# A change to a kernel

A Trainium2 kernel in Tile for eight cores. Each change is traced through the code before it is run; then its result is given, and at the end why.

## The inputs

From the reference program:

~~~python
D_MODEL = 1024
BATCH = 1
SEQ = 128
DEPTH = 2
DEC_BATCH = 1
DEC_SEQ = 512
PAST_LEN = 128
GRID_W = 64
SC_WIDTH = D_MODEL // 2
SC_KERNEL = 3
N_HEADS = 8
QK_DIM = 64
V_DIM = 2 * QK_DIM
ATTN_WIDTH = N_HEADS * V_DIM
CF_WIDTH = D_MODEL // 2
CF_KERNEL = 31
D_FF = 4 * D_MODEL
N_BRANCH = 3
Q_BLOCK = 128
ROPE_BASE = 10000.0
EPS = 1e-6
IN_SIZES = (SC_WIDTH, SC_WIDTH, SC_WIDTH,
            N_HEADS * 2 * QK_DIM, N_HEADS * 2 * QK_DIM, ATTN_WIDTH,
            2 * CF_WIDTH, D_MODEL, D_MODEL, D_MODEL)
IN_COLS = 3 * SC_WIDTH + 2 * N_HEADS * 2 * QK_DIM + ATTN_WIDTH + 2 * CF_WIDTH + N_BRANCH * D_MODEL
kernel_name = "hybrid_diff_flow_gated_branches_step"
_drawn_inputs = setup_float32
def setup_float32(seed: int = 0) -> dict:
    key = jax.random.key(0)
    ks = jax.random.split(key, 40)
    def nrm(i, shape, scale):
        return jax.random.normal(ks[i], shape, jnp.float32) * scale
    def gain(i, shape):
        return 1.0 + 0.05 * jax.random.normal(ks[i], shape, jnp.float32)
    D, L = D_MODEL, DEPTH
    return {
        "x_prompt": nrm(0, (BATCH, SEQ, D), 1.0),
        "x_sample": nrm(1, (DEC_BATCH, DEC_SEQ, D), 1.0),
        "cache_k": nrm(2, (DEC_BATCH, L, PAST_LEN, N_HEADS, 2, QK_DIM), 1.0),
        "cache_v": nrm(3, (DEC_BATCH, L, PAST_LEN, N_HEADS, V_DIM), 1.0),
        "c": nrm(4, (DEC_BATCH, D), 1.0),
        "c_ctx": nrm(5, (D,), 1.0),
        "w_mod": nrm(6, (L, D, 6 * D), 0.5 * D ** -0.5),
        "b_mod": nrm(7, (L, 6 * D), 0.02),
        "g_pre_mix": gain(8, (L, D)),
        "g_post_mix": gain(9, (L, D)),
        "g_pre_mlp": gain(10, (L, D)),
        "g_post_mlp": gain(11, (L, D)),
        "w_in": nrm(12, (L, D, IN_COLS), D ** -0.5),
        "sc_conv_w": nrm(13, (L, SC_KERNEL, SC_WIDTH), SC_KERNEL ** -0.5),
        "sc_w_out": nrm(14, (L, SC_WIDTH, D), SC_WIDTH ** -0.5),
        "lam_q1": nrm(15, (L, QK_DIM), 0.1),
        "lam_k1": nrm(16, (L, QK_DIM), 0.1),
        "lam_q2": nrm(17, (L, QK_DIM), 0.1),
        "lam_k2": nrm(18, (L, QK_DIM), 0.1),
        "subln_g": gain(19, (L, V_DIM)),
        "attn_w_out": nrm(20, (L, ATTN_WIDTH, D), ATTN_WIDTH ** -0.5),
        "cf_conv_w": nrm(21, (L, CF_KERNEL, CF_WIDTH), CF_KERNEL ** -0.5),
        "cf_conv_b": nrm(22, (L, CF_WIDTH), 0.02),
        "cf_ln_g": gain(23, (L, CF_WIDTH)),
        "cf_ln_b": nrm(24, (L, CF_WIDTH), 0.02),
        "cf_w_out": nrm(25, (L, CF_WIDTH, D), CF_WIDTH ** -0.5),
        "cf_b_out": nrm(26, (L, D), 0.02),
        "w_o": nrm(27, (L, D, D), D ** -0.5),
        "w_ff1": nrm(28, (L, D, D_FF), D ** -0.5),
        "w_ff2": nrm(29, (L, D_FF, D), D_FF ** -0.5),
    }
def setup_float32(seed=0):
    import zlib
    import numpy as np
    out = dict(_drawn_inputs(seed))
    spreads = {}
    factors = {'g_post_mlp': 3.016,
     'lam_q1': 7.766,
     'lam_k1': 8.0,
     'lam_q2': 26.003,
     'lam_k2': 6.938,
     'subln_g': 24.623,
     'cf_conv_b': 8.0,
     'cf_ln_g': 27.529,
     'cf_ln_b': 64.0,
     'cf_b_out': 47.271,
     'g_post_mix': 2.789}
    for name, (base, spread) in spreads.items():
        noise = np.random.default_rng([zlib.crc32(name.encode()), seed]).standard_normal(out[name].shape)
        drawn = base * np.exp(spread * noise) if base else spread * noise
        out[name] = __import__('jax').numpy.asarray(drawn.astype(out[name].dtype))
    for name, factor in factors.items():
        out[name] = (out[name] * factor).astype(out[name].dtype)
    return out
def setup_inputs():
    return {k: jnp.asarray(v).astype(jnp.bfloat16) for k, v in setup_float32(0).items()}
~~~

## The kernel

This version passes the check below. Parts that the changes do not touch are left out, as marked.

~~~python
import contextlib
import math
import ml_dtypes
import numpy as np
import concourse.bass as bass
from concourse import mybir
BF = mybir.dt.bfloat16
F32 = mybir.dt.float32
ACT = mybir.ActivationFunctionType
ALU = mybir.AluOpType
AX = mybir.AxisListType
ENG = mybir.EngineType
GROUPS = [list(range(8))]
EPS = 1e-6
def input_shard_spec():
    return {}
def _tables():
    pos = np.arange(512)
    row, col = pos // 64, pos % 64
    inv = 10000.0 ** (-np.arange(16, dtype=np.float64) / 16)
    cos = np.zeros((128, 512), np.float32)
    sin = np.zeros((128, 512), np.float32)
# ... lines 23 to 34 left out
def kernel(tc, ins, outs):
    with contextlib.ExitStack() as ctx:
        _body(tc, ins, outs, ctx)
def _body(tc, ins, outs, ctx):
# ... lines 39 to 44 left out
    ap_ = ctx.enter_context(tc.sbuf_pool(name="acts", bufs=1))
# ... lines 46 to 49 left out
    def bank(b, name, dtype=F32):
        return pP.tile([128, 512 if dtype == F32 else 1024], dtype, name=name, tag=f"b{b}{dtype}", offset=2048 * b)
    def bank2(b, name):
        return pP.tile([128, 1024], F32, name=name, tag=f"bb{b}", offset=2048 * b)
    turn = {"f": 0, "n": 0}
    def psF(name, dtype=F32):
        if turn["n"] == 1:
            return bank(6, name, dtype)
        ring = (6, 7) if turn["n"] == 0 else (6, 0, 1, 2)
        turn["f"] = (turn["f"] + 1) % len(ring)
        return bank(ring[turn["f"]], name, dtype)
    def pair(b, name):
        return [bank(b, name), bank(b + 1, name)]
    def mm(out, lhsT, rhs, start, stop):
        return nc.tensor.matmul(out, lhsT=lhsT, rhs=rhs, start=start, stop=stop)
    def half(t, h):
        return t[h][:, 0:320].rearrange("p (d t) -> p d t", t=80)
    def after(dma, inst):
        tc.add_manual_dep(dma.ins, inst.ins.name, mybir.DependencyInfo(mybir.DependencyClass.Sync, mybir.DependencyReason.DATA), reason="pace the loads")
    cst = cp.tile([128, 1472], BF, name="cst")
# ... lines 70 to 72 left out
    vec = cp.tile([80, 128], BF, name="vec")
# ... lines 74 to 76 left out
    xo = ap_.tile([80, 1024], BF, name="xo")
    nc.sync.dma_start(out=xo[0:64, :], in_=ins["x_sample"][0][bass.ds(pid * 64, 64), :])
    nc.sync.dma_start(out=xo[64:80, :], in_=ins["x_prompt"][0][bass.ds(pid * 16, 16), :])
    wmA = wp_.tile([128, 8, 256], BF, name="wmA", tag="wattn")
    nc.sync.dma_start(out=wmA[:], in_=wm[0].rearrange("(k p) c -> p k c", p=128)[:, :, bass.ds(pid * 256, 256)])
    bm = cp.tile([96, 128], BF, name="bm")
# ... lines 83 to 85 left out
    lamv = cp.tile([1, 4, 128], BF, name="lamv")
    for i, n in enumerate(("lam_q1", "lam_k1", "lam_q2", "lam_k2")):
        g.dma_start(out=lamv[0:1, i, :], in_=ins[n].rearrange("(a l) d -> a (l d)", a=1))
    W = {}
    def kp(w):
        return w.rearrange("(k p) c -> p k c", p=128)
    def small_loads():
        for c0 in (0, 64):
            nc.sync.dma_start(out=sv[0:62, c0:c0 + 64], in_=ins["cf_conv_w"].rearrange("l t c -> (l t) c")[:, bass.ds(pid * 64, 64)])
            nc.sync.dma_start(out=sv[62:68, c0:c0 + 64], in_=ins["sc_conv_w"].rearrange("l t c -> (l t) c")[:, bass.ds(pid * 64, 64)])
            nc.sync.dma_start(out=sv[68:70, c0:c0 + 64], in_=ins["cf_conv_b"][:, bass.ds(pid * 64, 64)])
            nc.sync.dma_start(out=sv[70:86, c0:c0 + 64], in_=ins["cf_ln_g"].rearrange("l (r c) -> (l r) c", c=64))
            nc.sync.dma_start(out=sv[86:102, c0:c0 + 64], in_=ins["cf_ln_b"].rearrange("l (r c) -> (l r) c", c=64))
        nc.sync.dma_start(out=sv[102:104, :], in_=ins["subln_g"][:, :])
        nc.sync.dma_start(out=cfb[0:1, :, :], in_=ins["cf_b_out"].rearrange("(a l) d -> a l d", a=1))
        nc.sync.dma_start(out=cst[:, 448:1472], in_=table[:, 448:1472])
    def load_win(l, between=None):
        wi = kp(ins["w_in"][l])
        qkv = wp_.tile([128, 8, 3, 128], BF, name="wqkv")
# ... lines 105 to 109 left out
        ct = wp_.tile([128, 8, 5, 64], BF, name="wct")
        for slot, off in ((3, 1024), (4, 5120), (1, 512), (2, 4608), (0, 0)):
            r.append(nc.sync.dma_start(out=ct[:, :, slot, :], in_=wi[:, :, bass.ds(pid * 64 + off, 64)]))
        gt = wp_.tile([128, 8, 384], BF, name="wgt")
# ... lines 114 to 117 left out
    def load_cache(l):
        ck = wp_.tile([128, 128], BF, name="ck")
        r = [nc.sync.dma_start(out=ck[:], in_=ins["cache_k"][0, l].rearrange("t h c d -> t (h c d)")[:, bass.ds(pid * 128, 128)])]
        vall = wp_.tile([128, 5, 128], BF, name="vall")
        r.append(nc.sync.dma_start(out=vall[:, 0, :], in_=ins["cache_v"][0, l].rearrange("t h e -> t (h e)")[:, bass.ds(pid * 128, 128)]))
        W["ck"], W["vall"] = ck, vall
        return r
    def load_mid(l):
        aw = wp_.tile([128, 8, 1024], BF, name="wattn")
        sc = wp_.tile([128, 4, 1024], BF, name="wsc")
        cf = wp_.tile([128, 4, 1024], BF, name="wcf")
        wo = wp_.tile([128, 8, 1024], BF, name="wo")
        r = [nc.sync.dma_start(out=aw[:], in_=kp(ins["attn_w_out"][l])),
             nc.sync.dma_start(out=sc[:], in_=kp(ins["sc_w_out"][l])),
             nc.sync.dma_start(out=cf[:], in_=kp(ins["cf_w_out"][l])),
             nc.sync.dma_start(out=wo[:], in_=kp(ins["w_o"][l]))]
        W["aw"], W["sc"], W["cf"], W["wo"] = aw, sc, cf, wo
        return r
    def load_ff(l):
        f1 = wp_.tile([128, 8, 512], BF, name="wff1")
        f2 = wp_.tile([128, 4, 1024], BF, name="wff2")
        r = [nc.sync.dma_start(out=f1[:], in_=kp(ins["w_ff1"][l])[:, :, bass.ds(pid * 512, 512)]),
             nc.sync.dma_start(out=f2[:], in_=kp(ins["w_ff2"][l][bass.ds(pid * 512, 512), :]))]
        W["f1"], W["f2"] = f1, f2
        return r
    def const(name, shape, val, dt=F32):
        t = cp.tile(shape, dt, name=name)
        v.memset(t[:], val)
        return t
# ... lines 147 to 151 left out
    mhalf = const("mhalf", [128, 2], -0.5)
    ones32 = const("ones32", [128, 128], 1.0)
    warm_src = const("warm_src", [128, 512], 0.0, BF)
    cfs = cp.tile([128, 544], BF, name="cfs")
    cfp = cp.tile([128, 160], BF, name="cfp")
    scs = cp.tile([128, 516], BF, name="scs")
    scp = cp.tile([128, 132], BF, name="scp")
    sv = cp.tile([104, 128], BF, name="sv")
    cfb = cp.tile([128, 2, 1024], BF, name="cfb")
    for t in (cfs, cfp, scs, scp, sv, cfb):
        v.memset(t[:], 0.0)
    def warm(n, cols=512):
        t = bank(0, "warm")
        for _ in range(n):
            mm(t[:, 0:cols], ones[:], warm_src[:, 0:cols], True, True)
    dum = sp.tile([128, 1], F32, name="dum")
# ... lines 168 to 170 left out
    cv = cp.tile([128, 16], F32, name="cv")
    v.tensor_copy(cv[:], pv[:, 0:16])
    cth = cp.tile([128, 16], F32, name="cth")
    s.activation(cth[:], cv[:], ACT.Tanh, scale=0.5)
    cT = cp.tile([128, 2, 8], BF, name="cT")
    csil = cp.tile([128, 16], F32, name="csil")
    v.scalar_tensor_tensor(csil[:], cth[:], 1.0, cv[:], ALU.add, ALU.mult)
    v.tensor_scalar(cT[:].rearrange("p a k -> p (a k)"), csil[:], 0.5, None, ALU.mult)
    def mod_mm(pm, w, t, t_out):
        for k in range(8):
            mm(pm[:, t_out * 2:t_out * 2 + 2], w[:, k, t * 128:t * 128 + 128], cT[:, :, k], k == 0, k == 7)
    def send(stream, ops, kind):
        res = []
        with tc.collective(replica_groups=GROUPS, shared_outs=[o for o, _, _ in ops], sems=len(ops), stream=stream) as cc:
            incs = []
            for i, (o, a, pat) in enumerate(ops):
                incs.append(cc.remote_dma_broadcast_einops(o, a, remote_sem=cc.sems[i], **{kind: pat}))
            for i, (o, a, pat) in enumerate(ops):
                res.append(cc.wait_inc(cc.sems[i], incs[i], acquire=[o]))
        return res
    xres = ap_.tile([128, 8, 80], F32, name="xres")
    for hf in range(2):
# ... lines 193 to 198 left out
    vT = cp.tile([128, 80], F32, name="vT")
# ... lines 200 to 203 left out
    mownA = ap_.tile([128, 4], F32, name="mownA")
# ... lines 205 to 207 left out
    bT = cp.tile([128, 2, 48], F32, name="bT")
    v.tensor_copy(bT[:].rearrange("p l k -> p (l k)"), pb[:, 0:96])
    mallA = ap_.tile([128, 8, 4], F32, name="mallA")
    send("m", [(mallA[:], mownA[:], "R p f -> S p R f")], "repeat")
    sqt = ap_.tile([128, 8, 80], BF, name="sqt")
    def stat_mm(pr, k0, k1):
        for k in range(k0, k1):
            mm(pr[0:80, 0:1], sqt[:, k, :], n1024[:], k == 0, k == 7)
    def rstd_a(pr, eps):
        va = sp.tile([80, 1], F32, name="va")
        v.tensor_scalar(va[:], pr[0:80, 0:1], eps, None, ALU.add)
        return va
    def rstd_b(pr, va):
        rs = sp.tile([80, 1], BF, name="rs")
        g.tensor_tensor(rs[:], va[:], mhalf[0:80, 0:1], ALU.pow)
        mm(pr[:, 128:208], rs[:].broadcast_to([80, 128]), ident[0:80, 0:80], True, True)
        rb = sp.tile([128, 80], BF, name="rb")
        s.activation(rb[:], pr[:, 128:208], ACT.Copy)
        return rb
    def bc(rb):
        return rb[:].unsqueeze(1).broadcast_to([128, 4, 80])
    def post_norm_add(pt, gain, eps, ready=None, out=None):
        pg = ap_.tile([128, 8, 80], BF, name="pg", tag="mt")
        pr = psF("pr")
# ... lines 232 to 237 left out
        for h in range(2):
            hs = slice(h * 4, h * 4 + 4)
            if h == 1:
                va = rstd_a(pr, eps)
                warm(2)
            v.tensor_tensor(pg[:, hs], half(pt, h), gain[:, hs], ALU.mult)
        rb = rstd_b(pr, va)
        warm(3)
        for h in range(2):
            hs = slice(h * 4, h * 4 + 4)
            v.tensor_tensor(pg[:, hs], pg[:, hs], bc(rb), ALU.mult)
        for h in range(2):
            hs = slice(h * 4, h * 4 + 4)
            v.tensor_tensor((xres if out is None else out)[:, hs], xres[:, hs], pg[:, hs], ALU.add)
    def pre_norm(S, H):
        pr = psF("pr2")
        xS = ap_.tile([128, 8, 80], BF, name="xS")
        for h in range(2):
            hs = slice(h * 4, h * 4 + 4)
            s.activation(sqt[:, hs], xres[:, hs], ACT.Square)
            stat_mm(pr, h * 4, h * 4 + 4)
        rb = None
        if S is not None:
            for h in range(2):
                hs = slice(h * 4, h * 4 + 4)
                v.tensor_tensor(xS[:, hs], xres[:, hs], S[:, hs], ALU.mult)
        va = rstd_a(pr, EPS)
        if S is not None:
            warm(2)
        rb = rstd_b(pr, va)
        if S is not None:
            warm(6)
        return rb, xS
    def pre_out(rb, xS, H):
        out = []
        for h in range(2):
            hs = slice(h * 4, h * 4 + 4)
            ho = ap_.tile([128, 4, 80], BF, name="hown", tag=f"hown{h}")
            v.tensor_tensor(xS[:, hs], xS[:, hs], bc(rb), ALU.mult)
            i = v.tensor_tensor(ho[:], xS[:, hs], H[:, hs], ALU.add)
            out += [ho[:, 0:2, :], ho[:, 2:4, :]]
        return out, i
    pre = {}
    def prep_sums():
        xb = ap_.tile([128, 8, 80], BF, name="xbf")
        sx = ap_.tile([128, 8, 80], BF, name="sxs", tag="xt")
        v.tensor_copy(xb[:], xres[:])
        s.activation(sx[:], xres[:], ACT.Square)
        pre["xb"], pre["sx"] = xb, sx
    def prep_mm(b):
        pr = bank(b, "prA")
        for k in range(8):
            mm(pr[0:80, 0:1], pre["sx"][:, k, :], n1024[:], k == 0, k == 7)
        ac = pre["ac"] = ap_.tile([80, 1], F32, name="ac")
        v.tensor_scalar(ac[:], pr[0:80, 0:1], EPS, None, ALU.add)
    def prep_fin(S):
        xs = ap_.tile([128, 8, 80], BF, name="xs2", tag="xS")
        v.tensor_tensor(xs[:], pre["xb"][:], S[:], ALU.mult)
        pre["xs"] = xs
    def fuse(key, G, S, dep):
        R = cp.tile([128, 8, 3], BF, name=f"fr{key}")
        after(g.memset(R[:, :, 0:1], 1.0 / 1024), dep)
        sq = cp.tile([128, 8, 2], F32, name=f"fq{key}")
        after(g.tensor_tensor(sq[:], G, G, ALU.mult), dep)
        after(g.tensor_scalar(R[:, :, 1:3], sq[:], 1.0 / 1024, None, ALU.mult), dep)
        U = cp.tile([128, 8, 2], BF, name=f"fu{key}")
        after(g.tensor_scalar(U[:], G, 1.0 / 512, None, ALU.mult), dep)
        GS = cp.tile([128, 8, 2], F32, name=f"fg{key}")
        after(g.tensor_tensor(GS[:], G, S, ALU.mult), dep)
        t = ap_.tile([128, 8, 80], BF, name="gs", tag="on")
# ... lines 308 to 310 left out
    def double_norm(pt, gain, H, ready=None):
        xb, xs, ac = pre["xb"], pre["xs"], pre["ac"]
        R, U, GS = pre["fuse"]
        ps_ = ap_.tile([128, 8, 80], BF, name="ps_", tag="xt")
        u = ap_.tile([128, 8, 80], BF, name="u", tag="vTs")
        pr, prb = bank(6, "pr"), bank(7, "prb")
        hs = [slice(0, 4), slice(4, 8)]
        for h in range(2):
            if ready is not None:
                ready(h)
            s.activation(sqt[:, hs[h]], half(pt, h), ACT.Square)
            for k in range(h * 4, h * 4 + 4):
                mm(pr[0:80, 0:3], sqt[:, k, :], R[:, k, :], k == 0, k == 7)
            v.tensor_tensor(u[:, hs[h]], half(pt, h), xb[:, hs[h]], ALU.mult)
        for k in range(8):
            mm(prb[0:80, 0:2], u[:, k, :], U[:, k, :], k == 0, k == 7)
        va = rstd_a(pr, EPS)
        sq = sp.tile([80, 1], F32, name="sq")
        kinds = ((slice(0, 64), 0), (slice(64, 80), 1))
        for rows, c in kinds:
            v.tensor_copy(sq[rows, :], pr[rows, 1 + c:2 + c])
        rs = sp.tile([80, 1], F32, name="rsf")
        g.tensor_tensor(rs[:], va[:], mhalf[0:80, 0:1], ALU.pow)
        rsb = sp.tile([80, 1], BF, name="rs")
        g.tensor_copy(rsb[:], rs[:])
        v.tensor_tensor(ps_[:, hs[0]], half(pt, 0), GS[:, hs[0]], ALU.mult)
        mm(pr[:, 128:208], rsb[:].broadcast_to([80, 128]), ident[0:80, 0:80], True, True)
        rb = sp.tile([128, 80], BF, name="rb")
        s.activation(rb[:], pr[:, 128:208], ACT.Copy)
        t1 = sp.tile([80, 1], F32, name="t1")
        for rows, c in kinds:
            v.scalar_tensor_tensor(t1[rows, :], sq[rows, :], rs[rows, :], prb[rows, c:c + 1], ALU.mult, ALU.add)
        v.scalar_tensor_tensor(t1[:], t1[:], rs[:], ac[:], ALU.mult, ALU.add)
        v.tensor_scalar(t1[:], t1[:], EPS, None, ALU.max)
        rs2 = sp.tile([80, 1], BF, name="rs2")
        g.tensor_tensor(rs2[:], t1[:], mhalf[0:80, 0:1], ALU.pow)
        v.tensor_tensor(ps_[:, hs[1]], half(pt, 1), GS[:, hs[1]], ALU.mult)
        warm(2)
        mm(prb[:, 128:208], rs2[:].broadcast_to([80, 128]), ident[0:80, 0:80], True, True)
        rb2 = sp.tile([128, 80], BF, name="rb2")
        s.activation(rb2[:], prb[:, 128:208], ACT.Copy)
        warm(6)
        out = []
        v.tensor_tensor(ps_[:, hs[0]], ps_[:, hs[0]], bc(rb), ALU.mult)
        for h in range(2):
            v.tensor_tensor(ps_[:, hs[h]], ps_[:, hs[h]], xs[:, hs[h]], ALU.add)
            if h == 0:
                v.tensor_tensor(ps_[:, hs[1]], ps_[:, hs[1]], bc(rb), ALU.mult)
            ho = ap_.tile([128, 4, 80], BF, name="hown", tag=f"hown{h}")
            v.tensor_tensor(ps_[:, hs[h]], ps_[:, hs[h]], bc(rb2), ALU.mult)
            v.tensor_tensor(ho[:], ps_[:, hs[h]], H[:, hs[h]], ALU.add)
            out += [ho[:, 0:2, :], ho[:, 2:4, :]]
        pre["upd"] = (pt, gain, rb)
        return out
    def update_x():
        pt, gain, rb = pre["upd"]
        pg = ap_.tile([128, 8, 80], BF, name="pg", tag="mt")
        for h in range(2):
            v.tensor_tensor(pg[:, h * 4:h * 4 + 4], half(pt, h), gain[:, h * 4:h * 4 + 4], ALU.mult)
        v.tensor_tensor(pg[:], pg[:], rb[:].unsqueeze(1).broadcast_to([128, 8, 80]), ALU.mult)
        return v.tensor_tensor(xres[:], xres[:], pg[:], ALU.add)
    def gather_h(hown, tag):
        hh = [ap_.tile([128, 2, 8, 2, 80], BF, name=f"{tag}{i}") for i in range(2)]
        send("h", [(hh[i // 2][:, i % 2], hown[i], "R p k j -> S p R k j") for i in range(4)], "repeat")
        return lambda k: hh[k // 4][:, (k % 4) // 2, :, k % 2, :]
    rb0, xS0 = pre_norm(None, None)
    MOD = [cp.tile([128, 48, 2], F32, name=f"mod{l}") for l in range(2)]
    DER = [cp.tile([128, 4, 8, 2], F32, name=f"der{l}") for l in range(2)]
    def bias_mod(eng, l, a, b, src):
        eng.tensor_tensor(MOD[l][:, a:b, :].rearrange("p (r t) c -> p r t c", r=8), src,
                          bT[:, l, a:b].rearrange("p (r t) -> p r t", r=8).unsqueeze(3).broadcast_to([128, 8, (b - a) // 8, 2]), ALU.add)
    def derive(eng, l, i):
        b, add = ((1, 1.0), (2, 0.0), (4, 1.0), (5, 0.0))[i]
        gv = vT[:, 16 + i * 16 + l * 8:16 + i * 16 + l * 8 + 8].unsqueeze(2).broadcast_to([128, 8, 2])
        eng.scalar_tensor_tensor(DER[l][:, i, :, :], MOD[l][:, b * 8:b * 8 + 8, :], add, gv, ALU.add, ALU.mult)
    EXP = {}
    def expand(eng, l, n, dep=None):
        m, d = MOD[l], DER[l]
        src = {"S1": d[:, 0], "G1": d[:, 1], "S2": d[:, 2], "G2": d[:, 3], "H1": m[:, 0:8], "H2": m[:, 24:32]}[n]
        t = ap_.tile([128, 8, 80], BF, name=f"x{n}", tag=f"x{n}")
        for j0, j1, c in ((0, 64, 0), (64, 80, 1)):
            o, a = t[:, :, j0:j1], src[:, :, c:c + 1].broadcast_to([128, 8, j1 - j0])
            i = eng.tensor_copy(o, a)
            if dep is not None:
                after(i, dep)
        EXP[n] = t
    bias_mod(v, 0, 0, 16, mallA[:].rearrange("p r (t c) -> p r t c", c=2))
    derive(v, 0, 0)
    expand(v, 0, "S1")
    expand(g, 0, "H1")
    for h in range(2):
        hs = slice(h * 4, h * 4 + 4)
# ... lines 403 to 412 left out
    for i, (pool, tag) in enumerate(((ap_, "h20"), (ap_, "h21"), (wp_, "kva0"), (wp_, "kva1"), (wp_, "wmx"))):
        t = pool.tile([128, 8, 256], BF, name=f"wmB{i}", tag=tag)
        off = pid * 512 + 2048 + i * 256 if i < 2 else pid * 768 + (i - 2) * 256
        after(nc.sync.dma_start(out=t[:], in_=kp(wm[0 if i < 2 else 1])[:, :, bass.ds(off, 256)]), hown_i)
        wmB.append(t)
    mid_loads = load_mid(0)
    CW, SW, LNG, LNB, SUBG, CVB = [], [], [], [], [], []
    nlam = cp.tile([128, 2], F32, name="nlam")
    svT = cp.tile([128, 104], F32, name="svT")
    def setup_layer(l, dep=None):
        def dp(i):
            if dep is not None:
                after(i, dep)
        wpt = cp.tile([128, 32], BF, name=f"wpt{l}")
# ... lines 427 to 429 left out
        cw = cp.tile([128, 32, 64], BF, name=f"cw{l}")
        dp(g.tensor_tensor(cw[:], ident2.unsqueeze(1).broadcast_to([128, 32, 64]), wpt[:].unsqueeze(2).broadcast_to([128, 32, 64]), ALU.mult))
        CW.append(cw)
        sw = cp.tile([128, 2, 2, 64], BF, name=f"sw{l}")
# ... lines 434 to 439 left out
        lg = cp.tile([128, 2, 8], F32, name=f"lg{l}")
# ... lines 441 to 444 left out
        sg = cp.tile([128, 1], F32, name=f"sg{l}")
        dp(g.tensor_scalar(sg[:], svT[:, 102 + l:103 + l], 1.0 - (0.8 - 0.6 * math.exp(-0.3 * l)), None, ALU.mult))
        SUBG.append(sg)
    def setup_lam():
        lpr = cp.tile([1, 2, 2, 64], F32, name="lpr")
        for i in range(2):
            v.tensor_tensor(lpr[0:1, i].rearrange("p l d -> p (l d)"), lamv[0:1, 2 * i, :], lamv[0:1, 2 * i + 1, :], ALU.mult)
        lsm = cp.tile([1, 4], F32, name="lsm")
        v.tensor_reduce(lsm[:], lpr[:].rearrange("p i l d -> p (i l) d"), AX.X, ALU.add)
        lex = cp.tile([1, 4], F32, name="lex")
        s.activation(lex[:], lsm[:], ACT.Exp)
        lng_ = cp.tile([1, 2], F32, name="lneg")
        v.tensor_tensor(lng_[:], lex[0:1, 2:4], lex[0:1, 0:2], ALU.subtract)
        for l in range(2):
            v.tensor_scalar(lng_[0:1, l:l + 1], lng_[0:1, l:l + 1], -(0.8 - 0.6 * math.exp(-0.3 * l)), None, ALU.add)
        pl = psF("pl")
        mm(pl[:, 0:2], ones32[0:1, :], lng_[:], True, True)
        v.tensor_copy(nlam[:], pl[:, 0:2])
    def setup_vectors():
        pv2 = psF("pv3", BF)
        nc.tensor.transpose(pv2[:, 0:104], sv[:], ident[0:104, 0:104])
        v.tensor_copy(svT[:], pv2[:, 0:104])
    prep_sums()
    kvout = [ap_.tile([128, 2, 128], BF, name=f"kvout{l}") for l in range(2)]
    kva = [None, None]
    for l in range(2):
        qkv, ct, gt, vall, ck = W["qkv"], W["ct"], W["gt"], W["vall"], W["ck"]
        sndY = ap_.tile([128, 8, 80], BF, name="sndY")
        sndO = ap_.tile([128, 8, 80], BF, name="sndO")
        sndG = [ap_.tile([128, 8, 80], BF, name=f"sndG{i}") for i in range(3)]
        rcvY = ap_.tile([128, 8, 80], BF, name="rcvY")
        rcvO = ap_.tile([128, 8, 80], BF, name="rcvO")
        rcvG = [ap_.tile([128, 8, 80], BF, name=f"rcvG{i}") for i in range(3)]
        def pmm(dst, lhs, k, smp):
            j0, j1 = (0, 64) if smp else (64, 80)
            return mm(dst.rearrange("p (r j) -> p r j", r=8), lhs, hh(k)[:, :, j0:j1], k == 0, k == 7)
        pq = [pair(2 * j, n) for j, n in enumerate(("pq", "pk", "pvv"))]
        def qkv_part(j, k0, k1):
            for k in range(k0, k1):
                i = pmm(pq[j][0][:, 0:512], qkv[:, k, j, :], k, True)
            for k in range(k0, k1):
                pmm(pq[j][1][:, 0:128], qkv[:, k, j, :], k, False)
            return i
        for j in range(3):
            qkv_part(j, 0, 2)
        qT = ap_.tile([128, 640], BF, name="qT")
        kT = ap_.tile([128, 768], BF, name="kT")
        raw = [ap_.tile([128, 512], BF, name=f"raw{j}") for j in range(2)]
        rdst = ((qT, 0, 512, 0.125), (kT, 128, 640, 1.0))
        def rope_a(j):
            dst, so, po, sc = rdst[j]
            s.activation(raw[j][:], pq[j][0][:, 0:512], ACT.Copy, scale=sc)
            s.activation(dst[:, po:po + 128], pq[j][1][:, 0:128], ACT.Copy, scale=sc)
        def rope_b(j):
            dst, so, po, sc = rdst[j]
            pw = psF("pw")
            mm(pw[:, 0:512], perm, raw[j][:], True, True)
            t1 = ap_.tile([128, 512], BF, name="rt1")
            t2 = ap_.tile([128, 512], BF, name="rt2")
            v.tensor_tensor(t1[:], raw[j][:], cosT, ALU.mult)
            v.tensor_tensor(t2[:], pw[:, 0:512], sinT, ALU.mult)
            v.tensor_tensor(dst[:, so:so + 512], t1[:], t2[:], ALU.add)
        if l == 0:
            setup_lam()
        prep_mm(7)
        last_qkv = qkv_part(0, 2, 8)
        rope_a(0)
        qkv_part(1, 2, 8)
        rope_a(1)
        rope_b(0)
        qkv_part(2, 2, 8)
        if l == 0:
            setup_vectors()
            setup_layer(0)
        vT_ = ap_.tile([128, 640], BF, name="vTs", tag="vTs")
        s.activation(vT_[:, 0:512], pq[2][0][:, 0:512], ACT.Copy)
        s.activation(vT_[:, 512:640], pq[2][1][:, 0:128], ACT.Copy)
        rope_b(1)
        if l == 1:
            mid_loads = load_mid(1)
            for d in mid_loads[:3]:
                after(d, last_qkv)
            for n in ("G1", "S2", "H2", "G2"):
                expand(g, 1, n, last_qkv)
        xt = ap_.tile([128, 640], BF, name="xt", tag="xt")
        bgs = ap_.tile([128, 8, 40], BF, name="bgs")
        def fill_gen():
            w4 = lambda k: ct[:, k, 3:5, :].rearrange("p a c -> p (a c)")
            w2 = lambda k: ct[:, k, 1:3, :].rearrange("p a c -> p (a c)")
            for (smp, a, b, fs, sc_) in ((True, 0, 512, cfs, scs), (False, 512, 640, cfp, scp)):
                n = b - a
                step = 2 if smp else 8
                pt = psF("pxz")
                for k in range(8):
                    pmm(pt[:, 0:n], w4(k), k, smp)
                    if k % step == step - 1 and k < 7:
                        yield
                s.activation(xt[64:128, a:b], pt[64:128, 0:n], ACT.Tanh, scale=0.5)
                s.activation(xt[0:64, a:b], pt[0:64, 0:n], ACT.Copy)
                yield
                pt1 = psF("pca") if smp or not turn["n"] else bank(5, "pca")
                for k in range(8):
                    pmm(pt1[:, 0:n], w2(k), k, smp)
                    if k % step == step - 1 and k < 7:
                        yield
                v.scalar_tensor_tensor(fs[64:128, 15:15 + n], xt[64:128, a:b], 1.0, pt1[64:128, 0:n], ALU.add, ALU.mult)
                v.tensor_tensor(sc_[0:64, 1:1 + n], xt[0:64, a:b], pt1[0:64, 0:n], ALU.mult)
                v.tensor_copy(fs[0:64, 14:14 + n], fs[64:128, 15:15 + n])
                g.tensor_copy(sc_[64:128, 0:n], sc_[0:64, 1:1 + n])
                yield
            pb_ = psF("pbg")
            for k in range(8):
                for b in range(2):
                    mm(pb_[b * 64:b * 64 + 64, 0:320].rearrange("p (r j) -> p r j", r=8), ct[:, k, 0, :],
                       hh(k).rearrange("p r (j two) -> p r j two", two=2)[:, :, :, 1 - b], k == 0, k == 7)
                if k % 2 == 1 and k < 7:
                    yield
            s.activation(bgs[:].rearrange("p r j -> p (r j)"), pb_[:, 0:320], ACT.Copy)
            yield
            pcv = psF("pcv")
            cw = CW[l][:].rearrange("p (i par) m -> p i (par m)", par=2)
            for i in range(16):
                mm(pcv[:, 0:256], cw[:, i, :], cfs[:, 2 * i:2 * i + 512].rearrange("p (n two) -> p n two", two=2)[:, :, 0], i == 0, i == 15)
                if i % 4 == 3:
                    yield
            for i in range(16):
                mm(pcv[:, 256:320], cw[:, i, :], cfp[:, 2 * i:2 * i + 128].rearrange("p (n two) -> p n two", two=2)[:, :, 0], i == 0, i == 15)
            s.activation(sndY[:, :, 0:32], pcv[:, 0:256].rearrange("p (r j) -> p r j", r=8), ACT.Identity, bias=CVB[l])
            s.activation(sndY[:, :, 32:40], pcv[:, 256:320].rearrange("p (r j) -> p r j", r=8), ACT.Identity, bias=CVB[l])
            psc = bank(5, "psc")
            for (a, b, t) in ((0, 256, scs), (256, 320, scp)):
                n = b - a
# ... lines 577 to 580 left out
            if l == 1:
                after(mid_loads[3], i)
            state["y"] = send("y", [(rcvY[:], sndY[:], "R p S j -> S p R j")], "rearrange")
            yield
            if l == 0:
                pm = psF("pmB")
                for t in range(10):
                    mod_mm(pm, wmB[t // 2], t % 2, t)
                    if t % 2 == 1:
                        yield
                mownB = ap_.tile([128, 20], F32, name="mownB")
                after(mid_loads[3], v.tensor_copy(mownB[:], pm[:, 0:20]))
                mallB = ap_.tile([128, 8, 20], F32, name="mallB")
                send("m", [(mallB[:], mownB[:], "R p f -> S p R f")], "repeat")
                state["mallB"] = mallB
                yield
                yield
                yield
            if l == 0:
                bias_mod(v, 0, 16, 48, state["mallB"][:, :, 0:8].rearrange("p r (t c) -> p r t c", c=2))
                bias_mod(v, 1, 0, 48, state["mallB"][:, :, 8:20].rearrange("p r (t c) -> p r t c", c=2))
                for i in range(1, 4):
                    derive(v, 0, i)
                for i in range(4):
                    derive(v, 1, i)
            for t in (1, 0, 2):
                for hf in range(2):
                    pg = psF("pg")
                    for k in range(8):
                        mm(pg[:, 0:320].rearrange("p (r j) -> p r j", j=80), gt[:, k, t * 128:t * 128 + 128], hh(k)[:, hf * 4:hf * 4 + 4, :], k == 0, k == 7)
                        if k == 3:
                            yield
                    i = s.activation(sndG[t][:, hf * 4:hf * 4 + 4, :], pg[:, 0:320].rearrange("p (r j) -> p r j", j=80), ACT.Sigmoid)
                    state["gate"] = i
                    if hf:
                        send(f"g{t}", [(rcvG[t][:], sndG[t][:], "R p S j -> S p R j")], "rearrange")
                    yield
        state = {}
        fg = fill_gen()
        def fill(n):
            for _ in range(n):
                if next(fg, "end") == "end":
                    return False
            return True
        fill(4)
        pt = bank(4, "pvt", BF)
        for i in range(5):
            nc.tensor.transpose(pt[:, i * 128:i * 128 + 128], vT_[:, i * 128:i * 128 + 128], ident)
# ... lines 629 to 634 left out
        PB = {}
        aT = ap_.tile([128, 5, 4, 128], BF, name="aT", tag="five")
        aTp = ap_.tile([128, 128], BF, name="aTp")
        on = ap_.tile([128, 5, 128], BF, name="on", tag="on")
        exD = {}
        def scores(i, c):
            tiles = []
            if True:
                r0 = c * 64
                t = bank2(2 * c, "pS")
                if i < 4:
                    q0 = i * 128
                    mm(t[:, 0:512], qT[r0:r0 + 64, q0:q0 + 128], kT[r0:r0 + 64, 0:512], True, True)
                    mm(t[:, 512:640], qT[r0:r0 + 64, q0:q0 + 128], kT[r0:r0 + 64, 512:640], True, True)
                else:
                    mm(t[:, 0:128], qT[r0:r0 + 64, 512:640], kT[r0:r0 + 64, 640:768], True, True)
                nk = 640 if i < 4 else 128
                nm = sp.tile([128, 1], F32, name="nm")
                v.tensor_reduce(nm[:], t[:, 0:nk], AX.X, ALU.max, negate=True)
                tiles.append((t, nm, nk))
            return tiles
        def expo(i, c, tiles):
            t, nm, nk = tiles[c]
            e = ap_.tile([128, 640], BF, name="ex", tag=f"ex{i % 2}{c}")
            sm = sp.tile([128, 1], F32, name="sm")
            s.activation(e[:, 0:nk], t[:, 0:nk], ACT.Exp, bias=nm[:], accum_out=sm[:])
            exD[i, c] = (e, sm)
        def scale(i, c):
            e, sm = exD[i, c]
            rc = sp.tile([128, 1], F32, name="rc")
            v.reciprocal(rc[:], sm[:])
            d = sp.tile([128, 128], BF, name="dg")
            if c == 0:
                v.tensor_scalar(d[:], ident, rc[:], None, ALU.mult)
            else:
                v.tensor_scalar(d[:], ident, rc[:], nlam[:, l:l + 1], ALU.mult, ALU.mult)
            exD[i, c] = (e, d)
# ... lines 672 to 685 left out
        PO = {}
        def avmm(i):
# ... lines 688 to 694 left out
            osq = ap_.tile([128, 128], BF, name="osq")
            oss = sp.tile([128, 1], F32, name="oss")
            s.activation(osq[:], po, ACT.Square, accum_out=oss[:])
            oms = sp.tile([128, 1], F32, name="oms")
            v.tensor_scalar(oms[:], oss[:], 1.0 / 128, EPS, ALU.mult, ALU.add)
            ors = sp.tile([128, 1], F32, name="ors")
            g.tensor_tensor(ors[:], oms[:], mhalf[:, 0:1], ALU.pow)
            return po, ors
        def o_scale(i, po, ors):
            v.tensor_scalar(on[:, i, :], po, ors[:], None, ALU.mult)
        def o_out(i):
            pot = PO[i][:, 128:192].bitcast(BF)
            nc.tensor.transpose(pot, on[:, i, :], ident)
            if i < 4:
                v.tensor_scalar(sndO[:, 2 * i:2 * i + 2, 0:64], pot.rearrange("p (r j) -> p r j", r=2), SUBG[l][:], None, ALU.mult)
            else:
                v.tensor_scalar(sndO[:, :, 64:80], pot.rearrange("p (r j) -> p r j", r=8), SUBG[l][:], None, ALU.mult)
        zr, yr = rcvY[:, :, 0:40], rcvY[:, :, 40:80]
        zc = ap_.tile([128, 8, 40], F32, name="zc")
        zq = ap_.tile([128, 8, 40], BF, name="zq")
        yp = ap_.tile([128, 4, 80], BF, name="yp")
        zp = ap_.tile([128, 4, 80], BF, name="zp")
        zt = ap_.tile([128, 8, 40], BF, name="zt")
        def packed(t, par, b):
            return t[par * 64:par * 64 + 64, :, :].rearrange("p r (j two) -> p r j two", two=2)[:, :, :, 1 - b]
        def unpacked(t, par, b):
            return t[b * 64:b * 64 + 64].rearrange("p (r q) j -> p r q j", q=2)[:, :, par, :]
        def ln1():
            pz = state["pz"] = bank(3, "pz")
            for r in range(8):
                mm(pz[:, 0:40], blk, rcvY[:, r, 0:40], r == 0, r == 7)
            v.tensor_tensor(zc[:], zr, pz[:, 0:40].unsqueeze(1).broadcast_to([128, 8, 40]), ALU.subtract)
            s.activation(zq[:], zc[:], ACT.Square)
            for par in range(2):
                for b in range(2):
                    g.tensor_copy(packed(yp, par, b), unpacked(yr, par, b))
        def ln2():
            pz = state["pz"]
            for r in range(8):
                mm(pz[0:40, 64:66], zq[:, r, :], n512b[:], r == 0, r == 7)
            zva = sp.tile([40, 2], F32, name="zva")
            v.tensor_scalar(zva[:], pz[0:40, 64:66], EPS, None, ALU.add)
            zrs = state["zrs"] = sp.tile([40, 2], BF, name="zrs")
            i = g.tensor_tensor(zrs[:], zva[:], mhalf[0:40, :], ALU.pow)
            if l == 0:
                for n in ("S2", "H2", "G1"):
                    expand(g, 0, n, i)
            fuse(f"a{l}", DER[l][:, 1], DER[l][:, 2], i)
        def ln3():
            pz, zrs = state["pz"], state["zrs"]
            for b in range(2):
                mm(pz[b * 64:b * 64 + 64, 128:168], zrs[:, b:b + 1].broadcast_to([40, 64]), ident[0:40, 0:40], True, True)
            v.tensor_tensor(zc[:], zc[:], pz[:, 128:168].unsqueeze(1).broadcast_to([128, 8, 40]), ALU.mult)
            v.tensor_tensor(zc[:], zc[:], LNG[l].unsqueeze(2).broadcast_to([128, 8, 40]), ALU.mult)
            v.tensor_tensor(zc[:], zc[:], LNB[l].unsqueeze(2).broadcast_to([128, 8, 40]), ALU.add)
        def ln4():
            s.activation(zt[:], zc[:], ACT.Tanh)
            for par in range(2):
                for b in range(2):
                    v.scalar_tensor_tensor(packed(zp, par, b), unpacked(zt, par, b), 1.0, unpacked(zc, par, b), ALU.add, ALU.mult)
        order = (4, 0, 1, 2, 3)
        nf = ((2, 2), (2, 2), (2, 2), (2, 2), (2, 2), (2, 2)) if l == 0 else ((2, 2), (2, 2), (2, 2), (2, 1), (2, 1), (2, 1))
        turn["n"] = 1
        rsd = {}
        for n in range(7):
            if n < 5:
                tl = scores(order[n], 0)
            if n >= 2:
# ... lines 763 to 766 left out
                combine(order[n - 1])
            if n < 5:
                expo(order[n], 0, tl)
                expo(order[n], 1, tl)
                scale(order[n], 0)
            if n == 4:
                s.activation(dum[:], mhalf[:, 0:1], ACT.Sigmoid)
                turn["n"] = 2
            if n < 6:
                fill(nf[n][0])
            if n >= 2:
                o_out(order[n - 2])
            if n < 5:
                scale(order[n], 1)
            if n < 6:
                fill(1)
            if 1 <= n <= 5:
                rsd[n - 1] = avmm(order[n - 1])
            if n == 5:
                ln1()
            if n < 6:
                fill(nf[n][1] - 1)
        turn["n"] = 0
        send("o", [(rcvO[:], sndO[:], "R p S j -> S p R j")], "rearrange")
        ln2()
        fill(1)
        ln3()
        fill(2)
        ln4()
        while fill(1):
            pass
        for d in load_ff(l):
            after(d, state["gate"])
        prep_fin(EXP["S2"])
        aw, sc, cf, wo = W["aw"], W["sc"], W["cf"], W["wo"]
        ya, yb, yc = pair(0, "ya"), pair(2, "yb"), pair(4, "yc")
        mt = ap_.tile([128, 3, 8, 80], BF, name="mt", tag="mt")
        def gate(gi, y, h):
            hs = slice(h * 4, h * 4 + 4)
            if gi == 2:
                v.tensor_tensor(mt[:, gi, hs], rcvG[gi][:, hs, :], half(y, h), ALU.mult)
            else:
                s.activation(mt[:, gi, hs], half(y, h), ACT.Copy)
                v.tensor_tensor(mt[:, gi, hs], rcvG[gi][:, hs, :], mt[:, gi, hs], ALU.mult)
# ... lines 811 to 818 left out
        for h in range(2):
            gate(0, ya, h)
            hs = slice(h * 4, h * 4 + 4)
            v.tensor_tensor(mt[:, 1, hs], mt[:, 1, hs], mt[:, 0, hs], ALU.add)
        for d in range(8):
            mm(half(yc, d // 4)[:, d % 4, :], cfb[:, l, d * 128:d * 128 + 128], ones[:, 0:80], True, False)
            for k in range(4):
                mm(half(yc, d // 4)[:, d % 4, :], cf[:, k, d * 128:d * 128 + 128], zp[:, k, :], False, k == 3)
            if d % 4 == 3:
                h = d // 4
                hs = slice(h * 4, h * 4 + 4)
                gate(2, yc, h)
                v.tensor_tensor(mt[:, 2, hs], mt[:, 2, hs], mt[:, 1, hs], ALU.add)
        pw = pair(2, "pwo")
        for kk in range(2):
            for d in range(8):
                for k in range(kk * 4, kk * 4 + 4):
                    mm(half(pw, d // 4)[:, d % 4, :], wo[:, k, d * 128:d * 128 + 128], mt[:, 2, k, :], k == 0 and d % 4 == 0, k == 7 and d % 4 == 3)
        hown = double_norm(pw, EXP["G1"], EXP["H2"])
        h2a = gather_h(hown, "h2")
# ... lines 839 to 845 left out
        kva[l] = wp_.tile([128, 8, 2, 128], BF, name=f"kva{l}")
# ... lines 847 to 850 left out
        ft = ap_.tile([128, 4, 8, 80], BF, name="ft", tag="five")
        for fp in range(2):
            pf = [pair(0, "pf"), pair(4, "pf")] if fp == 0 else [pair(2, "pf"), pair(0, "pf")]
            for kh in range(2):
                for fi in range(2):
                    for hf in range(2):
                        for k in ((0, 1) if kh == 0 else range(2, 8)):
                            f = fp * 2 + fi
                            i = mm(half(pf[fi], hf), f1[:, k, f * 128:f * 128 + 128], h2a(k)[:, hf * 4:hf * 4 + 4, :], k == 0, k == 7)
                        if kh == 1:
                            rl = ap_.tile([128, 4, 80], BF, name="rl", tag=f"rl{hf}")
                            s.activation(rl[:], half(pf[fi], hf), ACT.Relu)
                            v.tensor_tensor(ft[:, f, hf * 4:hf * 4 + 4, :], rl[:], rl[:], ALU.mult)
                if l == 0 and fp == 1 and kh == 0:
                    prep_mm(6)
                if l == 0 and fp == 1 and kh == 1:
                    prep_fin(EXP["S1"])
                if l == 0 and fp == 0 and kh == 1:
                    setup_layer(1, i)
                    for dm in load_win(1) + load_cache(1):
                        after(dm, i)
        fsnd2 = [ap_.tile([128, 2, 8, 2, 80], BF, name=f"fsnd{i}", tag=f"h2{i}") for i in range(2)]
        frcv2 = [ap_.tile([128, 2, 8, 2, 80], BF, name=f"frcv{i}", tag=f"h{i}") for i in range(2)]
        def pieces(t2):
            last = t2[1][:, 1].rearrange("p r d j -> p (r d j)").rearrange("p (d r j) -> p d r j", d=2, r=8)
            return [t2[0][:, 0], t2[0][:, 1], t2[1][:, 0], last[:, 0:1].rearrange("p d r j -> p r d j"), last[:, 1:2].rearrange("p d r j -> p r d j")]
        fsnd, frcv = pieces(fsnd2), pieces(frcv2)
        with tc.collective(replica_groups=GROUPS, shared_outs=frcv, sems=5, stream="f") as cc:
            incs = []
            for d in range(8):
                pf = pair((4, 2, 0)[d % 3], "pf2")
                for hf in range(2):
                    for k in range(4):
                        mm(half(pf, hf), f2[:, k, d * 128:d * 128 + 128], ft[:, k, hf * 4:hf * 4 + 4, :], k == 0, k == 3)
                    pc_ = d // 2 if d < 6 else d - 3
                    dst = fsnd[pc_][:, hf * 4:hf * 4 + 4, d % 2 if d < 6 else 0, :]
                    if hf:
                        s.activation(dst, half(pf, hf), ACT.Copy)
                    else:
                        v.tensor_copy(dst, half(pf, hf))
                if l == 0 and d == 3:
                    s.activation(dum[:], mhalf[:, 0:1], ACT.Exp)
                if d % 2 or d >= 6:
                    incs.append(cc.remote_dma_broadcast_einops(frcv[pc_], fsnd[pc_], remote_sem=cc.sems[pc_], rearrange="R p S d j -> S p R d j"))
            for i in range(5):
                cc.wait_inc(cc.sems[i], incs[i], acquire=[frcv[i]])
        pf = pair(4, "pfs")
        def reduce_piece(p):
            d0, n = ((0, 2), (2, 2), (4, 2), (6, 1), (7, 1))[p]
            for r in range(8):
                mm(half(pf, d0 // 4)[:, d0 % 4:d0 % 4 + n, :], ident, frcv[p][:, r], r == 0, r == 7)
        for i in range(3):
            reduce_piece(i)
        def reduce_half(h):
            if h == 1:
                reduce_piece(3)
                reduce_piece(4)
        xb = ap_.tile([128, 8, 80], BF, name="xb", tag="xS") if l else None
        if l == 0:
# ... lines 910 to 912 left out
            prep_sums()
        else:
            post_norm_add(pf, EXP["G2"], EPS, ready=reduce_half, out=xb)
    yo = ap_.tile([80, 2, 512], BF, name="yo", tag="xo")
    yall = [wp_.tile([80, 8, 512], BF, name=f"yall{h}", tag=("wattn", "wo")[h]) for h in range(2)]
    with tc.collective(replica_groups=GROUPS, shared_outs=[y[:] for y in yall], sems=2, stream="h") as cc:
        incs = []
        for h in range(2):
            pT = psF("pT", BF)
            for k in range(4):
                nc.tensor.transpose(pT[0:80, k * 128:k * 128 + 128], xb[:, h * 4 + k, :], ident)
# ... lines 924 to 932 left out
~~~

## The check

Each version is built for the chip and then run in the instruction-level simulator with its race detector on. The run must end, and the outputs must be finite and agree with the reference within bounds. A version can fail by a data race, a semaphore race, a deadlock, NaN or inf, wrong values, a read of memory that it has not written, or a refusal by the build. The simulator fills memory that was never written with NaN and refuses most reads of bytes that still belong to an earlier tile. Tile gives a tile its slot at its first write; tiles of one tag take their slots in the order in which the code first writes them, while other ready work may be reordered; a deadlock over slots is found when the kernel is built.

## Change 1, to the kernel above

~~~diff
--- before.py
+++ after.py
@@ -284,8 +284,8 @@
         v.tensor_copy(xb[:], xres[:])
         s.activation(sx[:], xres[:], ACT.Square)
         pre["xb"], pre["sx"] = xb, sx
-    def prep_mm(b):
-        pr = bank(b, "prA")
+    def prep_mm():
+        pr = psF("prA")
         for k in range(8):
             mm(pr[0:80, 0:1], pre["sx"][:, k, :], n1024[:], k == 0, k == 7)
         ac = pre["ac"] = ap_.tile([80, 1], F32, name="ac")
@@ -344,18 +344,19 @@
         v.tensor_scalar(t1[:], t1[:], EPS, None, ALU.max)
         rs2 = sp.tile([80, 1], BF, name="rs2")
         g.tensor_tensor(rs2[:], t1[:], mhalf[0:80, 0:1], ALU.pow)
+        v.tensor_tensor(ps_[:, hs[0]], ps_[:, hs[0]], bc(rb), ALU.mult)
+        v.tensor_tensor(ps_[:, hs[0]], ps_[:, hs[0]], xs[:, hs[0]], ALU.add)
         v.tensor_tensor(ps_[:, hs[1]], half(pt, 1), GS[:, hs[1]], ALU.mult)
         warm(2)
         mm(prb[:, 128:208], rs2[:].broadcast_to([80, 128]), ident[0:80, 0:80], True, True)
         rb2 = sp.tile([128, 80], BF, name="rb2")
         s.activation(rb2[:], prb[:, 128:208], ACT.Copy)
-        warm(6)
+        warm(10)
         out = []
-        v.tensor_tensor(ps_[:, hs[0]], ps_[:, hs[0]], bc(rb), ALU.mult)
-        for h in range(2):
-            v.tensor_tensor(ps_[:, hs[h]], ps_[:, hs[h]], xs[:, hs[h]], ALU.add)
-            if h == 0:
+        for h in range(2):
+            if h == 1:
                 v.tensor_tensor(ps_[:, hs[1]], ps_[:, hs[1]], bc(rb), ALU.mult)
+                v.tensor_tensor(ps_[:, hs[1]], ps_[:, hs[1]], xs[:, hs[1]], ALU.add)
             ho = ap_.tile([128, 4, 80], BF, name="hown", tag=f"hown{h}")
             v.tensor_tensor(ps_[:, hs[h]], ps_[:, hs[h]], bc(rb2), ALU.mult)
             v.tensor_tensor(ho[:], ps_[:, hs[h]], H[:, hs[h]], ALU.add)
@@ -457,6 +458,8 @@
         v.tensor_tensor(lng_[:], lex[0:1, 2:4], lex[0:1, 0:2], ALU.subtract)
         for l in range(2):
             v.tensor_scalar(lng_[0:1, l:l + 1], lng_[0:1, l:l + 1], -(0.8 - 0.6 * math.exp(-0.3 * l)), None, ALU.add)
+        return lng_
+    def bcast_lam(lng_):
         pl = psF("pl")
         mm(pl[:, 0:2], ones32[0:1, :], lng_[:], True, True)
         v.tensor_copy(nlam[:], pl[:, 0:2])
@@ -464,6 +467,7 @@
         pv2 = psF("pv3", BF)
         nc.tensor.transpose(pv2[:, 0:104], sv[:], ident[0:104, 0:104])
         v.tensor_copy(svT[:], pv2[:, 0:104])
+    warm(8)
     prep_sums()
     kvout = [ap_.tile([128, 2, 128], BF, name=f"kvout{l}") for l in range(2)]
     kva = [None, None]
@@ -499,14 +503,13 @@
             dst, so, po, sc = rdst[j]
             pw = psF("pw")
             mm(pw[:, 0:512], perm, raw[j][:], True, True)
-            t1 = ap_.tile([128, 512], BF, name="rt1")
-            t2 = ap_.tile([128, 512], BF, name="rt2")
+            t1 = ap_.tile([128, 512], BF, name="rt1", tag="rt1")
+            t2 = ap_.tile([128, 512], BF, name="rt2", tag="rt2")
             v.tensor_tensor(t1[:], raw[j][:], cosT, ALU.mult)
             v.tensor_tensor(t2[:], pw[:, 0:512], sinT, ALU.mult)
             v.tensor_tensor(dst[:, so:so + 512], t1[:], t2[:], ALU.add)
         if l == 0:
-            setup_lam()
-        prep_mm(7)
+            lng_ = setup_lam()
         last_qkv = qkv_part(0, 2, 8)
         rope_a(0)
         qkv_part(1, 2, 8)
@@ -520,6 +523,9 @@
         s.activation(vT_[:, 0:512], pq[2][0][:, 0:512], ACT.Copy)
         s.activation(vT_[:, 512:640], pq[2][1][:, 0:128], ACT.Copy)
         rope_b(1)
+        if l == 0:
+            bcast_lam(lng_)
+        prep_mm()
         if l == 1:
             mid_loads = load_mid(1)
             for d in mid_loads[:3]:
@@ -594,23 +600,23 @@
                 send("m", [(mallB[:], mownB[:], "R p f -> S p R f")], "repeat")
                 state["mallB"] = mallB
                 yield
-                yield
-                yield
-            if l == 0:
-                bias_mod(v, 0, 16, 48, state["mallB"][:, :, 0:8].rearrange("p r (t c) -> p r t c", c=2))
-                bias_mod(v, 1, 0, 48, state["mallB"][:, :, 8:20].rearrange("p r (t c) -> p r t c", c=2))
-                for i in range(1, 4):
-                    derive(v, 0, i)
-                for i in range(4):
-                    derive(v, 1, i)
             for t in (1, 0, 2):
+                if l == 0 and t == 2:
+                    bias_mod(v, 0, 16, 48, state["mallB"][:, :, 0:8].rearrange("p r (t c) -> p r t c", c=2))
+                    bias_mod(v, 1, 0, 48, state["mallB"][:, :, 8:20].rearrange("p r (t c) -> p r t c", c=2))
+                    for i in range(1, 4):
+                        derive(v, 0, i)
+                    for i in range(4):
+                        derive(v, 1, i)
                 for hf in range(2):
                     pg = psF("pg")
                     for k in range(8):
                         mm(pg[:, 0:320].rearrange("p (r j) -> p r j", j=80), gt[:, k, t * 128:t * 128 + 128], hh(k)[:, hf * 4:hf * 4 + 4, :], k == 0, k == 7)
                         if k == 3:
                             yield
-                    i = s.activation(sndG[t][:, hf * 4:hf * 4 + 4, :], pg[:, 0:320].rearrange("p (r j) -> p r j", j=80), ACT.Sigmoid)
+                    tg = ap_.tile([128, 320], F32, name="tg", tag=f"rt{1 + hf}")
+                    s.activation(tg[:], pg[:, 0:320], ACT.Tanh, scale=0.5)
+                    i = v.tensor_scalar(sndG[t][:, hf * 4:hf * 4 + 4, :].rearrange("p r j -> p (r j)"), tg[:], 0.5, 0.5, ALU.mult, ALU.add)
                     state["gate"] = i
                     if hf:
                         send(f"g{t}", [(rcvG[t][:], sndG[t][:], "R p S j -> S p R j")], "rearrange")
@@ -753,7 +759,7 @@
                 for b in range(2):
                     v.scalar_tensor_tensor(packed(zp, par, b), unpacked(zt, par, b), 1.0, unpacked(zc, par, b), ALU.add, ALU.mult)
         order = (4, 0, 1, 2, 3)
-        nf = ((2, 2), (2, 2), (2, 2), (2, 2), (2, 2), (2, 2)) if l == 0 else ((2, 2), (2, 2), (2, 2), (2, 1), (2, 1), (2, 1))
+        nf = ((2, 2), (2, 2), (2, 2), (2, 2), (2, 2), (2, 2))
         turn["n"] = 1
         rsd = {}
         for n in range(7):
@@ -770,7 +776,6 @@
                 expo(order[n], 1, tl)
                 scale(order[n], 0)
             if n == 4:
-                s.activation(dum[:], mhalf[:, 0:1], ACT.Sigmoid)
                 turn["n"] = 2
             if n < 6:
                 fill(nf[n][0])
@@ -862,7 +867,7 @@
                             s.activation(rl[:], half(pf[fi], hf), ACT.Relu)
                             v.tensor_tensor(ft[:, f, hf * 4:hf * 4 + 4, :], rl[:], rl[:], ALU.mult)
                 if l == 0 and fp == 1 and kh == 0:
-                    prep_mm(6)
+                    prep_mm()
                 if l == 0 and fp == 1 and kh == 1:
                     prep_fin(EXP["S1"])
                 if l == 0 and fp == 0 and kh == 1:
@@ -888,8 +893,6 @@
                         s.activation(dst, half(pf, hf), ACT.Copy)
                     else:
                         v.tensor_copy(dst, half(pf, hf))
-                if l == 0 and d == 3:
-                    s.activation(dum[:], mhalf[:, 0:1], ACT.Exp)
                 if d % 2 or d >= 6:
                     incs.append(cc.remote_dma_broadcast_einops(frcv[pc_], fsnd[pc_], remote_sem=cc.sems[pc_], rearrange="R p S d j -> S p R d j"))
             for i in range(5):
~~~

### Trace

1. Hunks in order.
 - `prep_mm` takes `psF("prA")` instead of a fixed bank (7 or 6).
 - `double_norm`: the first half's `bc(rb)` multiply and `xs` add move ahead of `rb2`; `warm(6)` becomes `warm(10)` on bank 0.
 - `setup_lam` is split; `bcast_lam(lng_)` takes the `psF("pl")` part.
 - `warm(8)` goes before the first `prep_sums()`.
 - `rope_b`: explicit tags `rt1`, `rt2`.
 - `prep_mm` and `bcast_lam` now follow `rope_b(1)`.
 - `fill_gen`: two bare yields go; the `bias_mod`/`derive` block moves to the start of t == 2; the gate's Sigmoid becomes Tanh through `tg` (tags `rt1`/`rt2`) plus a Vector multiply-add.
 - `nf` becomes the same for both layers.
 - Two table-preload activations on `dum` go, and the feed-forward call becomes `prep_mm()`.

2. `prep_mm`. With `turn["n"]` 0 the ring is (6, 7). In the projections `pq` holds banks 0 to 5, so `prA` meets only other ring tiles, which slots order. In the feed-forward part `pf` uses pairs 0, 4, 2, 0, so 6 and 7 are free of it. `pre["sx"]` and `pre["xb"]` are written by `prep_sums()` ahead of both call sites. `ac` is read first in `double_norm`, later in the code. No fault here.

3. `double_norm`. Does the early multiply read `rb` too soon? `s.activation(rb[:], pr[:, 128:208], ACT.Copy)` stands above it, and `ps_[:, hs[0]]` gets its `GS` product above that. `xs` comes from `prep_fin`. For h == 0 the sequence is still product, `rb`, `xs`, `rb2`, `H`; for h == 1 the same. The arithmetic is unchanged. `warm(10)` rewrites one bank 0 tile with start and stop both True, and nothing reads it.

4. `lng_` is returned and bound under `if l == 0`, and used under the same condition. `nlam` is written by `bcast_lam`, before the first `scale(i, 1)`, which comes after `fill(4)`. `lng_[0:1]` against `ones32[0:1, :]` is the same matmul as before. Closed.

5. Gate. tanh(x/2)·0.5 + 0.5 equals sigmoid(x). `tg` is [128, 320] F32, 1280 bytes, in slots that held 1024, so growth is small. ScalarE reads PSUM and writes SBUF; VectorE reads `tg` and writes bf16 to SBUF, both legal. `rope_b` of the layer is finished in code order before any `tg`, and all gates end in `while fill(1)` before the next layer's `rope_b`. `state["gate"]` is now a Vector instruction, which `after` takes the same way. The removed `dum` activations carried no data that the printed lines read, and no waits go with them.

6. The moved block. `derive(v, 0, 1..3)` and `bias_mod(v, 0, 16, 48, ...)` now run only when the generator reaches t == 2. Who reads those bytes? `ln2` at l == 0 does: `for n in ("S2", "H2", "G1"): expand(g, 0, n, i)`, then `fuse(f"a{l}", DER[l][:, 1], DER[l][:, 2], i)`. So the question is whether the generator gets that far before `ln2()` is called.

7. Yields at l == 0, counted in order.
 - Sample half: `pt`, k = 1, 3, 5 gives 1 to 3, then 4; `pt1` gives 5 to 7, then 8.
 - Prompt half, step 8: `k < 7` forbids inner yields; 9 and 10.
 - `pb_`: 11 to 13, then 14.
 - First `pcv` loop, i = 3, 7, 11, 15: 15 to 18.
 - After `send("y", ...)`: 19.
 - `pmB`, t = 1, 3, 5, 7, 9: 20 to 24.
 - After the `m` send: 25.
 - Gates t = 1: 26 to 29; t = 0: 30 to 33.
 Thus the block at t == 2 is executed by call 34.

8. Calls before `ln2()`. `fill(4)` gives 4. In the loop, n = 0: `fill(2)`, `fill(1)`, `fill(2 - 1)`, in all 4; n = 3 the same; n = 5 the same; n = 6 none. Six trips give 24, so 28 calls stand before `ln2()`. Call 28 stops at t = 1, hf = 1, k == 3. Six more calls are needed. `fill(1)` and `fill(2)` follow `ln2` and reach 31; only `while fill(1)` reaches 34.

9. Is that count upset by left-out lines (629–634, 672–685, 688–694, 763–766, and 577–580 within `fill_gen`)? They are not shown. The old code offers a check: with the three yields 25, 26, 27, the block ran on call 28, exactly the last one before `ln2()`. At l == 1 the old `nf` gave 4 + 12 + 3 = 19 calls before n == 4, so the first gate began on call 20, precisely after the Sigmoid preload and `turn["n"] = 2`. Both counts fit the printed calls with none hidden.

10. Consequence. In code order, `expand(g, 0, "S2", i)` copies `DER[0][:, 2]`, "H2" copies `MOD[0][:, 24:32]`, and "G1" copies `DER[0][:, 1]`, while the printed writers at that point are only `bias_mod(v, 0, 0, 16, ...)` and `derive(v, 0, 0)`. Those cover `MOD[0][:, 0:16]` and `DER[0][:, 0]`. Both tiles already have slots from these writes, so no slot wait arises. Dependencies follow the traced order, so the later `derive` becomes a write after the read and cannot supply the values. `fuse` reads the same unwritten `DER[0]` bytes. The tiles come from `cp` under their own names, so the bytes are fresh and hold the simulator's NaN fill.

11. Layer 1: `derive(v, 1, i)` runs before layer 0's generator ends, and layer 1's reads come later. No second fault there.

12. Weighing: the `ln2` reads of `DER[0]` and `MOD[0]` precede their writers on every schedule, in layer 0. The forecast is a read of never-written memory; NaN in the outputs would be its later face. The one doubt is a hidden `fill`, which step 9 makes unlikely.

Verdict before the run: it reads memory that it has not written, or goes out of bounds (chance of passing: 6 in 100).

### Result

The version read memory that it had not written, or went out of bounds.

~~~text
concourse.bass_interp.WorkerFailure: Worker process crashed during simulation: 1 (exit code 1), 2 (exit code 1), 4 (exit code 1), 5 (exit code 1), 6 (exit code 1), 7 (exit code 1)
Worker 1 raised RuntimeError: Attempt to read data for sbuf tensor der0_245 (id: 41) accessed memory that's uninitialized
(The other workers' errors are in this exception's `raised`, and on stderr.)
~~~

## Trying a fix

Steps 8 and 10 hold: worker 1's `der0_245` is `DER[0]`, read by `expand` at `ln2()` after 28 generator calls, while the block waits for call 34. The t == 0 start needs call 30, also late. Placing the block inside `ln2`, ahead of `expand`, fixes the order without counting yields.

~~~diff
--- before.py
+++ after.py
@@ -602,11 +602,4 @@
                 yield
             for t in (1, 0, 2):
-                if l == 0 and t == 2:
-                    bias_mod(v, 0, 16, 48, state["mallB"][:, :, 0:8].rearrange("p r (t c) -> p r t c", c=2))
-                    bias_mod(v, 1, 0, 48, state["mallB"][:, :, 8:20].rearrange("p r (t c) -> p r t c", c=2))
-                    for i in range(1, 4):
-                        derive(v, 0, i)
-                    for i in range(4):
-                        derive(v, 1, i)
                 for hf in range(2):
                     pg = psF("pg")
@@ -744,4 +737,10 @@
             i = g.tensor_tensor(zrs[:], zva[:], mhalf[0:40, :], ALU.pow)
             if l == 0:
+                bias_mod(v, 0, 16, 48, state["mallB"][:, :, 0:8].rearrange("p r (t c) -> p r t c", c=2))
+                bias_mod(v, 1, 0, 48, state["mallB"][:, :, 8:20].rearrange("p r (t c) -> p r t c", c=2))
+                for q in range(1, 4):
+                    derive(v, 0, q)
+                for q in range(4):
+                    derive(v, 1, q)
                 for n in ("S2", "H2", "G1"):
                     expand(g, 0, n, i)
~~~

`state["mallB"]` is set by call 25, before `ln2()` follows call 28, so every `MOD[0]` and `DER[0]` byte that `expand` and `fuse` read gets its writer first; layer 1 is filled too. The loop name `q` leaves `i`, the `pow` instruction, intact. What remains are faults the crash may have hidden: 512 more bytes for tags `rt1` and `rt2`, which the build accepted, and the banks of the moved `prep_mm`, which looked clean. A pass is expected. Chance of passing: 87 in 100.

The patched version passed the check.

The run confirms that writers traced ahead of `expand` and `fuse` cure the fault; the patched version was not run on a chip. The message names `der0_245`, not its reader; that the refused read was `expand`'s rather than `fuse`'s is only likely. "Without counting yields" is false: `state["mallB"]` must be set before `ln2()` is called; call 25 sets it, and `ln2()` follows call 28. Given up is the block's place among the gates; the start of t == 1, call 26, would also precede `ln2()`.

## Why change 1 failed

The deciding rule is the code's call order: a dependency follows the traced order, so a writer traced after a reader cannot supply its values. It comes with the simulator's refusal of unwritten bytes. Before the change, the two bare yields put the block on call 28, the last one ahead of `ln2()`.

A chip would be harmed (not run): by the code, the read is traced before its writer, so it takes whatever the bytes hold.

The trace in hindsight. Steps 7 and 8 decided it, and their counts hold. Step 9 rested on left-out lines and inferred that none hides a `fill`. Both results fit: the block had not run when `der0` was read, and in the patched version `state["mallB"]` was set by the time `ln2()` read it. Neither proves a count of exactly 28. Step 12's NaN in the outputs was a guess that no run shows. No second fault was named, and the patched version showed none.

To carry over. When a block moves inside a generator that other code steps by a fixed number of calls, recount the yields before the block and the calls before each reader of what it writes.
